# A change to a kernel

A Trainium2 kernel in Tile for eight cores. Each change is traced through the code before it is run; then its result is given, and at the end why.

## The inputs

From the reference program:

~~~python
D_MODEL = 1024
BATCH = 1
SEQ = 2048
DEPTH = 1
EXPAND = 2
D_INNER = EXPAND * D_MODEL
D_SB = D_INNER // 2
D_SSD = D_INNER - D_SB
SB_HEAD_DIM = 64
SB_HEADS = D_SB // SB_HEAD_DIM
SB_BLOCK = 128
SSD_HEAD_DIM = 64
SSD_HEADS = D_SSD // SSD_HEAD_DIM
SSD_GROUPS = 2
SSD_STATE = 128
SSD_CHUNK = 128
CONV_W = 4
CONV_DIM = D_SSD + 2 * SSD_GROUPS * SSD_STATE
D_IN_PROJ = 4 * D_SB + D_SSD + CONV_DIM + SSD_HEADS
EPS = 1e-6
kernel_name = "hymba_stickbreaking_ssd_layer"
_drawn_inputs = setup_float32
def setup_float32(seed: int = 0) -> dict:
    key = jax.random.key(0)
    ks = jax.random.split(key, 14)
    f32 = jnp.float32
    x = jax.random.normal(ks[0], (BATCH, SEQ, D_MODEL), f32)
    norm_w = 1.0 + 0.02 * jax.random.normal(ks[1], (DEPTH, D_MODEL), f32)
    w_in = jax.random.normal(ks[2], (DEPTH, D_MODEL, D_IN_PROJ), f32) * D_MODEL ** -0.5
    q_norm_w = 1.0 + 0.02 * jax.random.normal(ks[3], (DEPTH, SB_HEAD_DIM), f32)
    k_norm_w = 1.0 + 0.02 * jax.random.normal(ks[4], (DEPTH, SB_HEAD_DIM), f32)
    conv_w = jax.random.normal(ks[5], (DEPTH, CONV_W, CONV_DIM), f32) * CONV_W ** -0.5
    conv_b = 0.01 * jax.random.normal(ks[6], (DEPTH, CONV_DIM), f32)
    u = jax.random.uniform(ks[7], (DEPTH, SSD_HEADS), f32)
    dt0 = jnp.exp(u * (math.log(0.1) - math.log(0.001)) + math.log(0.001))
    dt_bias = dt0 + jnp.log(-jnp.expm1(-dt0))
    A_log = jnp.log(jax.random.uniform(ks[8], (DEPTH, SSD_HEADS), f32, minval=1.0, maxval=16.0))
    D_skip = 1.0 + 0.02 * jax.random.normal(ks[9], (DEPTH, SSD_HEADS), f32)
    sb_norm_w = 1.0 + 0.02 * jax.random.normal(ks[10], (DEPTH, D_SB), f32)
    ssd_norm_w = 1.0 + 0.02 * jax.random.normal(ks[11], (DEPTH, D_SSD), f32)
    w_out = jax.random.normal(ks[12], (DEPTH, D_INNER, D_MODEL), f32) * D_INNER ** -0.5
    return {"x": x, "norm_w": norm_w, "w_in": w_in, "q_norm_w": q_norm_w,
            "k_norm_w": k_norm_w, "conv_w": conv_w, "conv_b": conv_b,
            "dt_bias": dt_bias, "A_log": A_log, "D_skip": D_skip,
            "sb_norm_w": sb_norm_w, "ssd_norm_w": ssd_norm_w, "w_out": w_out}
def setup_float32(seed=0):
    import zlib
    import numpy as np
    out = dict(_drawn_inputs(seed))
    spreads = {}
    factors = {'q_norm_w': 8.0,
     'k_norm_w': 8.0,
     'conv_b': 7.279,
     'D_skip': 7.032,
     'sb_norm_w': 5.843,
     'ssd_norm_w': 5.686}
    for name, (base, spread) in spreads.items():
        noise = np.random.default_rng([zlib.crc32(name.encode()), seed]).standard_normal(out[name].shape)
        drawn = base * np.exp(spread * noise) if base else spread * noise
        out[name] = __import__('jax').numpy.asarray(drawn.astype(out[name].dtype))
    for name, factor in factors.items():
        out[name] = (out[name] * factor).astype(out[name].dtype)
    return out
def setup_inputs():
    return {k: jnp.asarray(v).astype(jnp.bfloat16) for k, v in setup_float32(0).items()}
~~~

## The kernel

This version passes the check below. Parts that the changes do not touch are left out, as marked.

~~~python
from concourse import bass, mybir
F32 = mybir.dt.float32
BF = mybir.dt.bfloat16
AF = mybir.ActivationFunctionType
ALU = mybir.AluOpType
AX = mybir.AxisListType
EPS = 1e-6
NEG = -29952.0
def input_shard_spec():
    return {}
def hi16(ap):
    names = " ".join("abcd"[i] for i in range(len(ap.shape) - 2))
    v = ap.bitcast(BF)
    return v.rearrange(f"p {names} (f two) -> p {names} f two", two=2)[..., 1]
def kernel(tc, ins, outs):
    nc = tc.nc
    x, w_in, w_out, out = ins["x"], ins["w_in"], ins["w_out"], outs[0]
    PS = bass.MemoryType.PSUM
# ... lines 19 to 35 stand in the diff
        xo = st[:, 0]
        nc.sync.dma_start(out=xo[:, 0, :], in_=x[0, bass.ds(pid * 128, 128), :])
        nc.scalar.dma_start(out=xo[:, 1, :], in_=x[0, bass.ds(pid_act * 128 + 1024, 128), :])
        xr = per.tile([128, 2, 1024], BF, name="xr")
        ident = cst.tile([128, 128], BF, name="ident")
# ... lines 41 to 46 left out
        W1 = per.tile([128, 8, 386], BF, name="W1", tag="W1", bufs=1)
        W2 = per.tile([128, 8, 256], BF, name="W2", tag="W2", bufs=1)
        W3 = per.tile([128, 8, 384], BF, name="W3", tag="W3", bufs=1)
# ... lines 50 to 57 left out
        hp = cst.tile([128, 3, 2], BF, name="hp")
        cw = cst.tile([128, 3, 5], BF, name="cw")
        onw = cst.tile([128, 16], BF, name="onw")
# ... lines 61 to 63 left out
        def late_loads(behind):
# ... lines 65 to 80 left out
            ld.append(nc.sync.dma_start(out=onw[:, 0:8], in_=ins["sb_norm_w"][0, :].rearrange("(k p) -> p k", p=128)))
            ld.append(nc.sync.dma_start(out=onw[:, 8:16], in_=ins["ssd_norm_w"][0, :].rearrange("(k p) -> p k", p=128)))
            for i in ld:
                tc.add_manual_dep(i.ins, behind.ins.name, mybir.DependencyInfo(mybir.DependencyClass.Sync, mybir.DependencyReason.DATA), reason="behind the all-gather")
        hT = [per.tile([128, 8, 8, 128], BF, name=f"hT{p}", tag="big", bufs=2) for p in range(2)]
# ... lines 86 to 92 stand in the diff
            nc.vector.tensor_scalar(out=hn[:], in0=xo[:, p, :], scalar1=rx[:], scalar2=None, op0=ALU.mult)
            tpp = mmt("tpx", BF)
            for k in range(8):
                nc.tensor.transpose(tpp[:, k * 128:(k + 1) * 128], hn[:, k * 128:(k + 1) * 128], ident[:])
            hw = nc.vector.tensor_tensor(out=hown[p], in0=tpp[:].rearrange("p (k t) -> p k t", k=8),
                                         in1=nw[:].unsqueeze(2).to_broadcast([128, 8, 128]), op=ALU.mult)
            with tc.collective(replica_groups=groups, shared_outs=[hT[p][:]], sems=1) as cc:
                (rs,) = cc.sems
                inc = cc.remote_dma_broadcast_einops(hT[p][:].rearrange("p r k t -> p r (k t)"), st[:, 1, p, :], remote_sem=rs, repeat="R p f -> S p R f")
# ... lines 102 to 115 left out
        sdmask = cst.tile([128, 128], BF, name="sdmask")
# ... lines 117 to 121 left out
        triu = cst.tile([128, 128], BF, name="triu")
# ... lines 123 to 127 left out
        v = per.tile([128, 16, 128], BF, name="v")
        dtr = per.tile([128, 16, 2], F32, name="dtr")
        wqk = cst.tile([128, 1], F32, name="wqk")
        nc.vector.tensor_scalar(out=wqk[:], in0=qkw[:, 0:1], scalar1=qkw[:, 1:2], scalar2=0.125, op0=ALU.mult, op1=ALU.mult)
        def proj_qkv(T):
# ... lines 133 to 151 stand in the diff
            qf = qn[:].rearrange("p a b -> p (a b)")
            nc.tensor.transpose(tq[:, 0:128], qf[:, 0:128], ident[:])
            nc.tensor.transpose(tq[:, 128:256], qf[:, 128:256], ident[:])
            sl = slice(T * 128, T * 128 + 128)
            for h in range(2):
                hs = slice(64 * h, 64 * h + 64)
                nc.vector.tensor_scalar(out=qz[h][hs, sl], in0=tq[hs, 0:128], scalar1=wqk[hs, :], scalar2=None, op0=ALU.mult)
            nc.scalar.copy(kT[:, sl], tq[:, 128:256])
# ... lines 160 to 165 stand in the diff
            if q4 == 0:
                dgs[i] = spp.tile([128, 4, 128], BF, name="dg", tag="dg", bufs=2)
                for t in range(4):
                    nc.vector.tensor_scalar(out=dgs[i][:, t, :], in0=ident[:], scalar1=cwf[:, i, t:t + 1], scalar2=None, op0=ALU.mult)
            acc = mmt("pc")
            for k in range(8):
                nc.tensor.matmul(acc[:], lhsT=W3[:, k, i * 128:(i + 1) * 128], rhs=hT[q4 // 2][:, 4 * (q4 % 2):4 * (q4 % 2) + 4, k, :], start=(k == 0), stop=(k == 7))
            u = spp.tile([128, 516], BF, name="U", tag="U", bufs=3)
            if q4 == 0:
                nc.vector.memset(u[:, 0:3], 0.0)
            else:
                nc.vector.tensor_copy(u[:, 0:3], U[i, q4 - 1][:, 512:515])
            nc.scalar.copy(u[:, 3:515], acc[:])
            U[i, q4] = u
        def conv(i, q4):
# ... lines 181 to 187 stand in the diff
            for k in range(8):
# ... lines 189 to 210 stand in the diff
            def __init__(self, u, Q, j1, h):
                self.u, self.Q, self.j1, self.h = u, Q, j1, h
# ... lines 213 to 219 stand in the diff
                for a in range(2):
                    j, off = self.j1 - a, self.offs[a]
                    n = 512 - off
                    z = mmt("z", tag=f"z{self.u % 2}", bufs=2)
# ... lines 224 to 230 stand in the diff
                self.out = None
                self.Y = [None, self.S[0]]
                if self.diag:
                    last = self.j1 % 4 == 1
                    if last:
                        self.Y[0] = Yd[Q, h]
                        self.Y[1] = self.grow(Yd[Q, h], self.S[0])
# ... lines 238 to 249 stand in the diff
            def second(self):
                for a in range(2):
                    z, S, Y = self.z[a], self.S[a], self.Y[a]
                    n = S.shape[1]
                    nc.tensor.matmul(z[:, 0:n], lhsT=ntri[:], rhs=hi16(S), start=False, stop=True, skip_group_check=True)
                    if Y is not None:
                        nc.tensor.matmul(z[:, n - Y.shape[1]:n], lhsT=nones[:], rhs=hi16(Y), start=False, stop=True, skip_group_check=True)
                    j = self.j1 - a
                    nc.vector.tensor_tensor(out=evw(self.Q, j // 4, self.h, j % 4)[0], in0=z[:, 0:n], in1=S, op=ALU.subtract)
        def carry(Q, J, Ys):
            cs = mmt("cs", tag="cs", bufs=1)
            for h in range(2):
                for i in range(4):
                    nc.tensor.matmul(cs[:, h * 4 + i:h * 4 + i + 1], lhsT=hi16(Ys[h][:, i * 128:(i + 1) * 128]), rhs=ones[:, 0:1], start=True, stop=True)
            if J == 2 * Q:
                G[Q] = cst.tile([128, 6, 8], F32, name=f"R{Q}")
# ... lines 266 to 352 stand in the diff
            with tc.collective(replica_groups=groups, shared_outs=[dst], sems=1) as cc:
                (rs,) = cc.sems
                inc = cc.remote_dma_broadcast_einops(dst, gsend[:], remote_sem=rs, rearrange="R p S f -> S p R f")
                cc.wait_inc(rs, inc, acquire=[dst])
        def send4(i, g, Q):
# ... lines 358 to 395 stand in the diff
        dAh = lat.tile([128, 32], BF, name="dAh")
        dAl = lat.tile([128, 32], BF, name="dAl")
        acs = lat.tile([128, 32], F32, name="acs")
        ea = lat.tile([128, 16, 2], F32, name="ea")
        de = lat.tile([128, 16, 2], F32, name="de")
        dec = lat.tile([128, 16, 2], F32, name="dec")
        diagD = cst.tile([128, 128], BF, name="diagD")
# ... lines 403 to 409 stand in the diff
            nc.vector.tensor_copy(dAh[:], fl(dA))
            nc.vector.tensor_tensor(out=dAl[:], in0=fl(dA), in1=dAh[:], op=ALU.subtract)
            a1 = mmt("a1", tag="cs", bufs=1)
            nc.tensor.matmul(a1[:, 0:32], lhsT=triuf[:], rhs=fl(dA), start=True, stop=True)
            a2 = mmt("a2")
            nc.tensor.matmul(a2[:, 0:32], lhsT=onesf[:], rhs=fl(dA), start=True, stop=True)
# ... lines 416 to 492 stand in the diff
            sp = mmt("ssg", tag="cs", bufs=1)
            for s in range(8):
                nc.tensor.matmul(sp[:, 0:1], lhsT=sq[:, s, :, :], rhs=ones[:, 0:1], start=(s == 0), stop=(s == 7))
            ss = cst.tile([128, 1], F32, name=f"ss{i}{p}")
            nc.vector.tensor_copy(ss[:], sp[:, 0:1])
# ... lines 498 to 500 left out
        def rnorm_q(Q):
            p, q = divmod(Q, 2)
            hs = slice(64 * q, 64 * q + 64)
            sq = lat.tile([128, 8, 64], BF, name="sqq", tag="sqg", bufs=1)
            nc.vector.tensor_tensor(out=sq[:], in0=grecv[0][p][:, :, q, :], in1=grecv[0][p][:, :, q, :], op=ALU.mult)
            sp = mmt("ssg", tag="cs", bufs=1)
# ... lines 507 to 513 left out
        def share(ob, Q0, nq, ns):
# ... lines 515 to 519 left out
            with tc.collective(replica_groups=groups, shared_outs=[dst], sems=1) as cc:
                (rs,) = cc.sems
                inc = cc.remote_dma_broadcast_einops(dst, ob[P, ns], remote_sem=rs, repeat="R p f -> S p R f")
# ... lines 523 to 525 left out
                hs = slice(64 * (q0 + q), 64 * (q0 + q) + 64)
                nc.sync.dma_start(out=out[0, Q * 512:Q * 512 + 512, ns].rearrange("(s t) d -> t s d", t=64), in_=ofull[hs, :, ns])
        shared = {}
        NS = [slice(0, 512), slice(512, 1024)]
        def half_ssd(p):
# ... lines 531 to 537 stand in the diff
            return t
        def half_sb(p, t):
# ... lines 540 to 546 stand in the diff
            share(ob, 2 * p, 2, slice(0, 1024))
        def half_sb_q(Q, t, ob):
            p, q = divmod(Q, 2)
# ... lines 550 to 580 stand in the diff
~~~

## The check

Each version is built for the chip and then run in the instruction-level simulator with its race detector on. The run must end, and the outputs must be finite and agree with the reference within bounds. A version can fail by a data race, a semaphore race, a deadlock, NaN or inf, wrong values, a read of memory that it has not written, or a refusal by the build. The simulator fills memory that was never written with NaN and refuses most reads of bytes that still belong to an earlier tile. Tile gives a tile its slot at its first write; tiles of one tag take their slots in the order in which the code first writes them, while other ready work may be reordered; a deadlock over slots is found when the kernel is built. The race detector takes semaphore waits and drains, with what follows from them, as order. Queue order serves between TensorE's matmuls and transposes, except in the row-tile case below; on another engine it does not order a compute instruction's write after an earlier compute instruction's read, whatever the distance. It also counts as data races, when nothing orders them, two engines on one PSUM bank and 32-partition quadrant, reads included; two matmuls from different row tiles of one tiling mode into one bank and quadrant; and two Pool instructions in which different Q7 cores both read or both write the same 16 partitions, the cores being counted from each operand's start partition. A wait on an engine's compute instruction covers its earlier compute instructions. Most reads of SBUF or PSUM bytes last written under another tensor's name are refused, padding included.

## Change 1, to the kernel above

~~~diff
--- before.py
+++ after.py
@@ -19,17 +19,16 @@
     groups = [list(range(8))]
     pid = nc.sync.partition_id()
     pid_act = nc.scalar.partition_id()
-    NoSync = mybir.DependencyInfo(mybir.DependencyClass.NoSync, mybir.DependencyReason.DATA)
-    def after(inst, prev):
-        tc.add_manual_dep(inst.ins, prev.ins.name, NoSync, reason="table order")
     from contextlib import ExitStack
     es = ExitStack()
     with es, nc.allow_non_contiguous_dma(reason="small parameter loads"):
         cst = es.enter_context(tc.tile_pool(name="cst", bufs=1))
         per = es.enter_context(tc.tile_pool(name="per", bufs=1))
         ps = es.enter_context(tc.tile_pool(name="ps", bufs=1, space=PS))
-        early = ExitStack()
-        spp = early.enter_context(tc.tile_pool(name="spp", bufs=1))
+        spp = es.enter_context(tc.tile_pool(name="spp", bufs=1))
+        lat = spp
+        def k2(name, shape, dt=F32):
+            return spp.tile(shape, dt, name=name, tag="k2", bufs=8)
         def mmt(name, dt=F32, tag="mm", bufs=2):
             return ps.tile([128, 512 if dt == F32 else 1024], dt, name=name, tag=tag, bufs=bufs)
         st = per.tile([128, 2, 2, 1024], BF, name="st", tag="st", bufs=1)
@@ -86,7 +85,7 @@
         hown = [st[:, 1, p, :].rearrange("p (k t) -> p k t", k=8) for p in range(2)]
         for p in range(2):
             ssx = cst.tile([128, 1], F32, name=f"ssx{p}")
-            hn = spp.tile([128, 1024], BF, name="hn", tag="hn", bufs=2)
+            hn = k2("hn", [128, 1024], BF)
             nc.scalar.activation(hn[:], xo[:, p, :], AF.Square, accum_out=ssx[:])
             rx = cst.tile([128, 1], F32, name=f"rx{p}")
             rsq(rx[:], ssx[:], 1.0 / 1024, 1)
@@ -133,19 +132,19 @@
             acc = mmt("pqkv")
             for k in range(8):
                 nc.tensor.matmul(acc[:, 0:386], lhsT=h_tile(T, k), rhs=W1[:, k, :], start=(k == 0), stop=(k == 7))
-            raw = spp.tile([128, 4, 64], F32, name="raw", tag="raw", bufs=3)
-            rf = raw[:].rearrange("p a b -> p (a b)")
+            rs_ = k2("raw", [128, 2, 4, 64])
+            raw, sq = rs_[:, 0], rs_[:, 1]
+            rf = raw.rearrange("p a b -> p (a b)")
             nc.scalar.copy(rf, acc[:, 0:256])
             nc.scalar.copy(v[:, T, :], acc[:, 256:384])
             nc.vector.tensor_tensor(out=dtr[:, T, :], in0=acc[:, 384:386], in1=hp[:, 0, :], op=ALU.add)
-            sq = spp.tile([128, 4, 64], F32, name="sq", tag="sq", bufs=2)
-            nc.scalar.activation(sq[:].rearrange("p a b -> p (a b)"), rf, AF.Square)
+            nc.scalar.activation(sq.rearrange("p a b -> p (a b)"), rf, AF.Square)
             ss = cst.tile([128, 4], F32, name="ssq", tag="ssq", bufs=4)
-            nc.vector.tensor_reduce(ss[:], sq[:], axis=AX.X, op=ALU.add)
+            nc.vector.tensor_reduce(ss[:], sq, axis=AX.X, op=ALU.add)
             rq = cst.tile([128, 4], F32, name="rq", tag="rq", bufs=4)
             rsq(rq[:], ss[:], 1.0 / 64, 4)
             qn = spp.tile([128, 4, 64], BF, name="qn", tag="qn", bufs=3)
-            nc.vector.tensor_tensor(out=qn[:], in0=raw[:], in1=rq[:].unsqueeze(2).to_broadcast([128, 4, 64]), op=ALU.mult)
+            nc.vector.tensor_tensor(out=qn[:], in0=raw, in1=rq[:].unsqueeze(2).to_broadcast([128, 4, 64]), op=ALU.mult)
             return qn
         def turn_qk(T, qn):
             tq = mmt("tq", BF, tag="tp", bufs=1)
@@ -160,6 +159,7 @@
         xbc = [per.tile([128, 2048], BF, name=f"xbc{i}") for i in range(3)]
         cwf = cst.tile([128, 3, 5], F32, name="cwf")
         nc.vector.tensor_copy(cwf[:], cw[:])
+        nc.vector.tensor_scalar(out=cwf[:, :, 4:5], in0=cwf[:, :, 4:5], scalar1=0.5, scalar2=None, op0=ALU.mult)
         dgs = {}
         U = {}
         def proj_xbc(i, q4):
@@ -181,7 +181,7 @@
             cv = mmt("cv")
             for t in range(4):
                 nc.tensor.matmul(cv[:], lhsT=dgs[i][:, t, :], rhs=U[i, q4][:, t:t + 512], start=(t == 0), stop=(t == 3))
-            nc.scalar.activation(xbc[i][:, 512 * q4:512 * q4 + 512], cv[:], AF.Identity, bias=cwf[:, i, 4:5])
+            nc.scalar.activation(xbc[i][:, 512 * q4:512 * q4 + 512], cv[:], AF.Identity, bias=cwf[:, i, 4:5], scale=0.5)
         zh = per.tile([128, 16, 256], BF, name="zh", tag="st", bufs=1)
         def proj_z(T):
             acc = mmt("pz")
@@ -189,22 +189,22 @@
                 nc.tensor.matmul(acc[:, 0:256], lhsT=h_tile(T, k), rhs=W2[:, k, :], start=(k == 0), stop=(k == 7))
             nc.vector.tensor_scalar(out=zh[:, T, :], in0=acc[:, 0:256], scalar1=0.5, scalar2=None, op0=ALU.mult)
         Et = {}
-        e3 = per.tile([128, 6, 2048], BF, name="e3", tag="e3", bufs=1)
-        for Q in range(4):
+        def alloc_e(Q):
+            if Q == 3:
+                e3 = per.tile([128, 6, 2048], BF, name="e3", tag="e3", bufs=1)
             for J in range(Q + 1):
                 for h in range(2):
                     if J == Q:
-                        Et[Q, J, h] = per.tile([128, 1280], BF, name=f"E{Q}{J}{h}")[:]
+                        Et[Q, J, h] = per.tile([128, 1280], BF, name=f"E{Q}{J}{h}", tag="Ed", bufs=4)[:]
                     elif Q == 3:
                         Et[Q, J, h] = e3[:, 2 * J + h, :]
                     else:
-                        Et[Q, J, h] = per.tile([128, 2048], BF, name=f"E{Q}{J}{h}")[:]
+                        Et[Q, J, h] = per.tile([128, 2048], BF, name=f"E{Q}{J}{h}", tag="Eo", bufs=4)[:]
         DOFF = [0, 512, 896, 1152]
         def evw(Q, J, h, b):
             if J == Q:
                 return Et[Q, J, h][:, DOFF[b]:DOFF[b] + 512 - 128 * b], 128 * b
             return Et[Q, J, h][:, 512 * b:512 * b + 512], 0
-        last_sp = [None]
         G = {}
         Yd = {}
         class Step:
@@ -213,7 +213,7 @@
                 self.diag = j1 >= 4 * Q
                 self.offs = [max(0, 128 * (j - 4 * Q)) for j in (j1, j1 - 1)]
             def first(self):
-                S = spp.tile([128, 1024], F32, name="S", tag="S", bufs=5)
+                S = spp.tile([128, 1024], F32, name="S", tag="S", bufs=4)
                 self.z, self.S = [], []
                 at = 0
                 Q, h = self.Q, self.h
@@ -224,7 +224,7 @@
                     nc.tensor.matmul(z[:, 0:n], lhsT=kT[:, j * 128:(j + 1) * 128], rhs=qz[h][:, Q * 512 + off:Q * 512 + 512], start=True, stop=True)
                     if self.diag:
                         nc.tensor.matmul(z[:, 0:128], lhsT=ident[:], rhs=sbmask[:], start=False, stop=True, skip_group_check=True)
-                    last_sp[0] = nc.scalar.activation(S[:, at:at + n], z[:, 0:n], AF.Softplus)
+                    nc.scalar.activation(S[:, at:at + n], z[:, 0:n], AF.Softplus)
                     self.z.append(z)
                     self.S.append(S[:, at:at + n])
                     at += n
@@ -238,12 +238,12 @@
                     if not last or Q > 0:
                         self.out = Yd[Q, h] = self.grow(self.Y[1], self.S[1])
                 elif self.j1 > 1:
-                    Y = spp.tile([128, 512], F32, name="Y", tag="Y", bufs=5)
+                    Y = k2("Y", [128, 512])
                     nc.gpsimd.tensor_tensor(out=Y[:], in0=self.S[0], in1=self.S[1], op=ALU.add)
                     self.out = Y[:]
             def grow(self, Y, S):
                 n = S.shape[1]
-                Y2 = spp.tile([128, 512], F32, name="Y", tag="Y", bufs=5)
+                Y2 = k2("Y", [128, 512])
                 nc.gpsimd.tensor_copy(Y2[:, 0:128], S[:, 0:128])
                 nc.gpsimd.tensor_tensor(out=Y2[:, 128:n], in0=Y, in1=S[:, 128:n], op=ALU.add)
                 return Y2[:, 0:n]
@@ -266,87 +266,16 @@
                 nc.vector.tensor_copy(G[Q][:, J - 1, :], cs[:, 0:8])
             else:
                 nc.vector.tensor_tensor(out=G[Q][:, J - 1, :], in0=cs[:, 0:8], in1=G[Q][:, J, :], op=ALU.add)
-        dts = per.tile([128, 32], F32, name="dts")
-        waiting = []
-        def qkv_piece(T):
-            waiting.append((T, proj_qkv(T)))
-            if len(waiting) > 2:
-                turn_qk(*waiting.pop(0))
-        conv_wait = []
-        def xbc_piece(i, q4):
-            proj_xbc(i, q4)
-            conv_wait.append((i, q4))
-        fill = [(1.7, lambda T=T: qkv_piece(T), T) for T in range(4, 8)]
-        xb = [(i, q4) for i in range(3) for q4 in range(4)]
-        def add_xbc(n):
-            for _ in range(n):
-                i, q4 = xb.pop(0)
-                fill.append((2.1, lambda i=i, q4=q4: xbc_piece(i, q4), None))
-                if conv_lag:
-                    ci = conv_lag.pop(0)
-                    fill.append((1.05, lambda ci=ci: conv(*ci), None))
-                conv_lag.append((i, q4))
-        conv_lag = []
-        for T in range(8, 16):
-            fill.append((1.7, lambda T=T: qkv_piece(T), T))
-            add_xbc(1)
-        add_xbc(4)
-        fill.append((1.05, lambda: conv(*conv_lag[0]), None))
-        for T in range(16):
-            fill.append((1.06, lambda T=T: proj_z(T), None))
-        def need_tiles(T1):
-            while any(f[2] is not None and f[2] <= T1 for f in fill):
-                fill.pop(0)[1]()
-            while waiting and waiting[0][0] <= T1:
-                turn_qk(*waiting.pop(0))
-        NSTEP = 1.9
-        with tc.manual_schedule(engines={mybir.EngineType.PE}):
-            for T in range(4):
-                qkv_piece(T)
-            steps = []
-            u = 0
-            for Q in range(4):
-                for j1 in range(4 * Q + 3, 0, -2):
-                    for h in range(2):
-                        steps.append(Step(u, Q, j1, h))
-                        u += 1
-            need_tiles(3)
-            steps[0].first()
-            credit = 0.0
-            pend = []
-            for u, st_ in enumerate(steps):
-                credit += NSTEP
-                while fill and credit > 0:
-                    c, f, _ = fill.pop(0)
-                    f()
-                    credit -= c
-                if u + 1 < len(steps):
-                    nx = steps[u + 1]
-                    if nx.Q != st_.Q:
-                        need_tiles(4 * nx.Q + 3)
-                        if nx.Q == 3:
-                            last_sp[0] = nc.scalar.activation(dts[:], dtr[:].rearrange("p a b -> p (a b)"), AF.Softplus)
-                    nx.first()
-                st_.second()
-                for c in pend:
-                    carry(*c)
-                pend = []
-                Q, J = st_.Q, st_.j1 // 2
-                if st_.h == 1 and 0 < J <= 2 * Q:
-                    pend.append((Q, J, [steps[u - 1].out, st_.out]))
-            for c, f, _ in fill:
-                f()
-        early.close()
-        lat = es.enter_context(tc.tile_pool(name="lat", bufs=1, reuse_waits="tile"))
-        def actx(*a, **kw):
-            r = nc.scalar.activation(*a, **kw)
-            after(r, last_sp[0])
-            return r
         def gates(Q):
             z4 = zh[:, 4 * Q:4 * Q + 4, :]
-            th = lat.tile([128, 4, 256], BF, name="th", tag="th", bufs=2)
-            actx(th[:], z4, AF.Tanh)
+            th = k2("th", [128, 4, 256], BF)
+            nc.scalar.activation(th[:], z4, AF.Tanh)
             nc.vector.scalar_tensor_tensor(out=z4, in0=th[:], scalar=1.0, in1=z4, op0=ALU.add, op1=ALU.mult)
+        def silu_xbc(i, hf):
+            xb = xbc[i][:, 1024 * hf:1024 * hf + 1024]
+            th = k2("th", [128, 1024], BF)
+            nc.scalar.activation(th[:], xb, AF.Tanh)
+            nc.vector.scalar_tensor_tensor(out=xb, in0=th[:], scalar=1.0, in1=xb, op0=ALU.add, op1=ALU.mult)
         grecv = [[lat.tile([128, 8, 2, 64], BF, name=f"gr{i}{p}") for p in range(2)] for i in range(2)]
         def exchange(i, Q, gsend):
             dst = grecv[i][Q // 2][:, :, Q % 2, :]
@@ -358,38 +287,47 @@
             tp = mmt("tg", BF, tag="tp", bufs=1)
             for a in range(4):
                 nc.tensor.transpose(tp[:, a * 128:(a + 1) * 128], g[:, a, :], ident[:])
-            gsend = lat.tile([128, 8, 64], BF, name="gs", tag="gs", bufs=3)
+            gsend = lat.tile([128, 8, 64], BF, name="gs", tag="gs", bufs=2)
             nc.vector.tensor_copy(gsend[:].rearrange("p a b -> p (a b)"), tp[:, 0:512])
             exchange(i, Q, gsend)
-        def attn_B(Q):
-            acc = lat.tile([128, 4, 2, 64], F32, name="oacc", tag="oacc", bufs=2)
+        oacc, Gq = {}, {}
+        def exp_g(Q):
             if Q > 0:
-                Gq = cst.tile([128, 6, 2, 4], F32, name=f"G{Q}")
-                actx(Gq[:, 0:2 * Q].rearrange("p a b c -> p (a b c)"), G[Q][:, 0:2 * Q, :].rearrange("p a b -> p (a b)"), AF.Exp, scale=-1.0)
-            for J in range(Q, -1, -1):
+                Gq[Q] = cst.tile([128, 6, 2, 4], F32, name=f"G{Q}")
+                nc.scalar.activation(Gq[Q][:, 0:2 * Q].rearrange("p a b c -> p (a b c)"), G[Q][:, 0:2 * Q, :].rearrange("p a b -> p (a b)"), AF.Exp, scale=-1.0)
+        def exp_e(Q, J, h):
+            E = Et[Q, J, h]
+            nc.scalar.activation(E, E, AF.Exp)
+        def pv(Q, J, half):
+            o = mmt("o")
+            ov = o[:].rearrange("p (i h d) -> p i h d", i=4, h=2)
+            for i in range(4):
                 for h in range(2):
-                    E = Et[Q, J, h]
-                    actx(E, E, AF.Exp)
-                for half in ([(0, 1, 2, 3)] if J == Q else [(2, 3), (0, 1)]):
-                    o = mmt("o", tag="z0", bufs=2)
-                    ov = o[:].rearrange("p (i h d) -> p i h d", i=4, h=2)
-                    for i in range(4):
-                        for h in range(2):
-                            bs = [b for b in half if J < Q or b <= i]
-                            for n, b in enumerate(bs):
-                                e, off = evw(Q, J, h, b)
-                                nc.tensor.matmul(ov[:, i, h, :], lhsT=e[:, i * 128 - off:i * 128 - off + 128], rhs=v[:, 4 * J + b, 64 * h:64 * h + 64],
-                                                 start=(n == 0), stop=(n == len(bs) - 1))
-                    if J == Q:
-                        nc.vector.tensor_copy(acc[:], ov)
-                    else:
-                        tmp = lat.tile([128, 4, 2, 64], F32, name="otmp", tag="otmp", bufs=2)
-                        gb = Gq[:, 2 * J + half[0] // 2, :, :].rearrange("p h i -> p i h").unsqueeze(3).to_broadcast([128, 4, 2, 64])
-                        nc.vector.tensor_tensor(out=tmp[:], in0=ov, in1=gb, op=ALU.mult)
-                        nc.gpsimd.tensor_tensor(out=acc[:], in0=acc[:], in1=tmp[:], op=ALU.add)
+                    bs = [b for b in half if J < Q or b <= i]
+                    for n, b in enumerate(bs):
+                        e, off = evw(Q, J, h, b)
+                        nc.tensor.matmul(ov[:, i, h, :], lhsT=e[:, i * 128 - off:i * 128 - off + 128], rhs=v[:, 4 * J + b, 64 * h:64 * h + 64],
+                                         start=(n == 0), stop=(n == len(bs) - 1))
+            if J == Q:
+                oacc[Q] = lat.tile([128, 4, 2, 64], F32, name="oacc", tag="oacc", bufs=2)
+                nc.vector.tensor_copy(oacc[Q][:], ov)
+            else:
+                acc = oacc[Q]
+                tmp = k2("otmp", [128, 4, 2, 64])
+                gb = Gq[Q][:, 2 * J + half[0] // 2, :, :].rearrange("p h i -> p i h").unsqueeze(3).to_broadcast([128, 4, 2, 64])
+                nc.vector.tensor_tensor(out=tmp[:], in0=ov, in1=gb, op=ALU.mult)
+                nc.gpsimd.tensor_tensor(out=acc[:], in0=acc[:], in1=tmp[:], op=ALU.add)
+        def pv_list(Q):
+            r = [(0.9, lambda: pv(Q, Q, (0, 1, 2, 3)))]
+            for J in range(Q - 1, -1, -1):
+                for half in ((2, 3), (0, 1)):
+                    r.append((0.6, lambda J=J, half=half: pv(Q, J, half)))
+            return r
+        def attn_end(Q):
             g = lat.tile([128, 4, 128], BF, name="gsb", tag="g", bufs=2)
-            nc.vector.tensor_tensor(out=g[:], in0=acc[:].rearrange("p i h d -> p i (h d)"), in1=zh[:, 4 * Q:4 * Q + 4, 0:128], op=ALU.mult)
-            send4(0, g, Q)
+            nc.vector.tensor_tensor(out=g[:], in0=oacc[Q][:].rearrange("p i h d -> p i (h d)"), in1=zh[:, 4 * Q:4 * Q + 4, 0:128], op=ALU.mult)
+            return lambda: send4(0, g, Q)
+        dts = per.tile([128, 32], F32, name="dts")
         ab = cst.tile([128, 2], F32, name="ab")
         dtb = dts[:].rearrange("p (a b) -> p a b", b=2)
         dA = lat.tile([128, 16, 2], F32, name="dA")
@@ -403,7 +341,7 @@
         state = lat.tile([128, 128], F32, name="state")
         fl = lambda t: t[:].rearrange("p a b -> p (a b)")
         def ssd_setup():
-            actx(ab[:], hp[:, 1, :], AF.Exp)
+            nc.scalar.activation(ab[:], hp[:, 1, :], AF.Exp)
             nab = cst.tile([128, 2], F32, name="nab")
             nc.vector.tensor_scalar(out=nab[:], in0=ab[:], scalar1=-1.0, scalar2=None, op0=ALU.mult)
             nc.vector.tensor_tensor(out=dA[:], in0=dtb, in1=nab[:].unsqueeze(1).to_broadcast([128, 16, 2]), op=ALU.mult)
@@ -416,77 +354,100 @@
             nc.vector.tensor_copy(acs[:], a1[:, 0:32])
             dd = lat.tile([128, 32], F32, name="dd")
             nc.vector.tensor_tensor(out=dd[:], in0=a2[:, 0:32], in1=acs[:], op=ALU.subtract)
-            actx(fl(de), dd[:], AF.Exp)
-            actx(fl(ea), acs[:], AF.Exp)
-            actx(fl(dec), a2[:, 0:32], AF.Exp)
+            nc.scalar.activation(fl(de), dd[:], AF.Exp)
+            nc.scalar.activation(fl(ea), acs[:], AF.Exp)
+            nc.scalar.activation(fl(dec), a2[:, 0:32], AF.Exp)
             for h in range(2):
                 hsl = slice(64 * h, 64 * h + 64)
                 nc.vector.tensor_scalar(out=diagD[:, hsl], in0=ident[:, hsl], scalar1=hp[:, 2, h:h + 1], scalar2=None, op0=ALU.mult)
             nc.vector.memset(state[:], 0.0)
-        def ssd4(c0):
-            yd = mmt("yd", tag="z1", bufs=2)
-            yo = mmt("yo", tag="z1", bufs=2)
-            for c2 in (c0, c0 + 2):
-                ar = mmt("ar")
-                for a in range(4):
-                    ch = c2 * 2 + a
-                    sl = ar[:, a * 128:(a + 1) * 128]
-                    nc.tensor.matmul(sl, lhsT=dAh[:, ch:ch + 1].to_broadcast([128, 128]), rhs=triu[:], start=True, stop=False)
-                    nc.tensor.matmul(sl, lhsT=dAl[:, ch:ch + 1].to_broadcast([128, 128]), rhs=triu[:], start=False, stop=False)
-                    nc.tensor.matmul(sl, lhsT=ident[:], rhs=sdmask[:], start=False, stop=True)
-                seg = lat.tile([128, 4, 128], F32, name="seg", tag="seg", bufs=1)
-                nc.vector.tensor_tensor(out=seg[:], in0=ar[:].rearrange("p (a t) -> p a t", a=4), in1=acs[:, c2 * 2:c2 * 2 + 4].unsqueeze(2).to_broadcast([128, 4, 128]), op=ALU.subtract)
-                L = lat.tile([128, 2, 2, 128], BF, name="L", tag="L", bufs=2)
-                actx(L[:].rearrange("p c h t -> p (c h t)"), seg[:].rearrange("p a t -> p (a t)"), AF.Exp)
-                cb = mmt("cb")
-                for a in range(2):
-                    cs = slice((c2 + a) * 128, (c2 + a) * 128 + 128)
-                    nc.tensor.matmul(cb[:, a * 128:a * 128 + 128], lhsT=xbc[1][:, cs], rhs=xbc[2][:, cs], start=True, stop=True)
-                wt = lat.tile([128, 2, 2, 128], BF, name="wt", tag="wt", bufs=2)
-                nc.vector.tensor_tensor(out=wt[:], in0=cb[:, 0:256].rearrange("p (c t) -> p c t", c=2).unsqueeze(2).to_broadcast([128, 2, 2, 128]), in1=L[:], op=ALU.mult)
-                for a in range(2):
-                    c = c2 + a
-                    ci = c - c0
-                    cs = slice(c * 128, c * 128 + 128)
-                    tp = mmt("tx", BF, tag="tp", bufs=1)
-                    nc.tensor.transpose(tp[:, 0:128], xbc[0][:, cs], ident[:])
-                    nc.tensor.transpose(tp[:, 128:256], xbc[1][:, cs], ident[:])
-                    xdt = lat.tile([128, 2, 64], BF, name="xdt", tag="xdt", bufs=2)
-                    nc.vector.tensor_tensor(out=xdt[:], in0=tp[:, 0:128].rearrange("p (h d) -> p h d", h=2), in1=dtb[:, c, :].unsqueeze(2).to_broadcast([128, 2, 64]), op=ALU.mult)
-                    bt = lat.tile([128, 128], BF, name="bt", tag="bt", bufs=2)
-                    nc.scalar.copy(bt[:], tp[:, 128:256])
-                    xde = lat.tile([128, 2, 64], BF, name="xde", tag="xde", bufs=2)
-                    nc.gpsimd.tensor_tensor(out=xde[:], in0=xdt[:], in1=de[:, c, :].unsqueeze(2).to_broadcast([128, 2, 64]), op=ALU.mult)
-                    y = yd[:, ci * 128:ci * 128 + 128]
-                    nc.tensor.matmul(y, lhsT=xbc[0][:, cs], rhs=diagD[:], start=True, stop=True)
+        Lt, wts, xds = {}, {}, {}
+        La = [per.tile([128, 4, 2, 2, 128], BF, name=f"L{i}", tag=f"W{1 + 2 * i}", bufs=1) for i in range(0)]
+        def ssd_seg(p2):
+            c2 = 2 * p2
+            if p2 % 4 == 0:
+                La.append(per.tile([128, 4, 2, 2, 128], BF, name=f"L{p2 // 4}", tag=("W1", "W3")[p2 // 4], bufs=1))
+            ar = mmt("ar")
+            for a in range(4):
+                ch = c2 * 2 + a
+                sl = ar[:, a * 128:(a + 1) * 128]
+                nc.tensor.matmul(sl, lhsT=dAh[:, ch:ch + 1].to_broadcast([128, 128]), rhs=triu[:], start=True, stop=False)
+                nc.tensor.matmul(sl, lhsT=dAl[:, ch:ch + 1].to_broadcast([128, 128]), rhs=triu[:], start=False, stop=False)
+                nc.tensor.matmul(sl, lhsT=ident[:], rhs=sdmask[:], start=False, stop=True)
+            seg = k2("seg", [128, 4, 128])
+            nc.vector.tensor_tensor(out=seg[:], in0=ar[:].rearrange("p (a t) -> p a t", a=4), in1=acs[:, c2 * 2:c2 * 2 + 4].unsqueeze(2).to_broadcast([128, 4, 128]), op=ALU.subtract)
+            Lt[p2] = La[p2 // 4][:, p2 % 4], seg
+        def ssd_exp(p2):
+            L, seg = Lt[p2]
+            nc.scalar.activation(L.rearrange("p c h t -> p (c h t)"), seg[:].rearrange("p a t -> p (a t)"), AF.Exp)
+        def ssd_a(p2):
+            cb = mmt("cb")
+            for a in range(2):
+                cs = slice((2 * p2 + a) * 128, (2 * p2 + a) * 128 + 128)
+                nc.tensor.matmul(cb[:, a * 128:a * 128 + 128], lhsT=xbc[1][:, cs], rhs=xbc[2][:, cs], start=True, stop=True)
+            wt = lat.tile([128, 2, 2, 128], BF, name="wt", tag="wt", bufs=2)
+            nc.vector.tensor_tensor(out=wt[:], in0=cb[:, 0:256].rearrange("p (c t) -> p c t", c=2).unsqueeze(2).to_broadcast([128, 2, 2, 128]), in1=Lt[p2][0], op=ALU.mult)
+            tp = mmt("tx", BF, tag="tp", bufs=1)
+            for a in range(2):
+                cs = slice((2 * p2 + a) * 128, (2 * p2 + a) * 128 + 128)
+                nc.tensor.transpose(tp[:, a * 128:a * 128 + 128], xbc[0][:, cs], ident[:])
+                nc.tensor.transpose(tp[:, 256 + a * 128:384 + a * 128], xbc[1][:, cs], ident[:])
+            dt2 = dtb[:, 2 * p2:2 * p2 + 2, :].rearrange("p a b -> p (a b)").unsqueeze(2).to_broadcast([128, 4, 64])
+            de2 = de[:, 2 * p2:2 * p2 + 2, :].rearrange("p a b -> p (a b)").unsqueeze(2).to_broadcast([128, 4, 64])
+            xdt = lat.tile([128, 4, 64], BF, name="xdt", tag="xdt", bufs=2)
+            nc.vector.tensor_tensor(out=xdt[:], in0=tp[:, 0:256].rearrange("p (h d) -> p h d", d=64), in1=dt2, op=ALU.mult)
+            bt = lat.tile([128, 256], BF, name="bt", tag="bt", bufs=2)
+            nc.scalar.copy(bt[:], tp[:, 256:512])
+            xde = lat.tile([128, 4, 64], BF, name="xde", tag="xde", bufs=2)
+            nc.gpsimd.tensor_tensor(out=xde[:], in0=xdt[:], in1=de2, op=ALU.mult)
+            wts[p2] = wt, xdt, bt, xde
+        gss = {}
+        def ssd_b(p2):
+            wt, xdt, bt, xde = wts[p2]
+            yy = mmt("yy")
+            yd, yo = yy[:, 0:256], yy[:, 256:512]
+            for a in range(2):
+                c = 2 * p2 + a
+                cs = slice(c * 128, c * 128 + 128)
+                y = yd[:, a * 128:a * 128 + 128]
+                nc.tensor.matmul(y, lhsT=xbc[0][:, cs], rhs=diagD[:], start=True, stop=True)
+                for h in range(2):
+                    nc.tensor.matmul(y[:, 64 * h:64 * h + 64], lhsT=wt[:, a, h, :], rhs=xdt[:, 2 * a + h, :], start=False, stop=True, skip_group_check=True)
+            st = mmt("st", tag="cs", bufs=1)
+            for a in range(2):
+                if 2 * p2 + a < 15:
+                    nc.tensor.matmul(st[:, a * 128:a * 128 + 128], lhsT=bt[:, a * 128:a * 128 + 128], rhs=xde[:, 2 * a:2 * a + 2, :].rearrange("p h d -> p (h d)"), start=True, stop=True)
+            for a in range(2):
+                c = 2 * p2 + a
+                stb = lat.tile([128, 128], BF, name="stb", tag="stb", bufs=4)
+                nc.vector.tensor_copy(stb[:], state[:])
+                cs = slice(c * 128, c * 128 + 128)
+                nc.tensor.matmul(yo[:, a * 128:a * 128 + 128], lhsT=xbc[2][:, cs], rhs=stb[:], start=True, stop=True)
+                if c < 15:
                     for h in range(2):
-                        nc.tensor.matmul(y[:, 64 * h:64 * h + 64], lhsT=wt[:, a, h, :], rhs=xdt[:, h, :], start=False, stop=True, skip_group_check=True)
-                    stb = lat.tile([128, 128], BF, name="stb", tag="stb", bufs=2)
-                    nc.scalar.copy(stb[:], state[:])
-                    nc.tensor.matmul(yo[:, ci * 128:ci * 128 + 128], lhsT=xbc[2][:, cs], rhs=stb[:], start=True, stop=True)
-                    if c < 15:
-                        st = mmt("st")
-                        nc.tensor.matmul(st[:, 0:128], lhsT=bt[:], rhs=xde[:].rearrange("p h d -> p (h d)"), start=True, stop=True)
-                        for h in range(2):
-                            hsl = slice(64 * h, 64 * h + 64)
-                            nc.vector.scalar_tensor_tensor(out=state[:, hsl], in0=state[:, hsl], scalar=dec[:, c, h:h + 1], in1=st[:, hsl], op0=ALU.mult, op1=ALU.add)
-            y1 = lat.tile([128, 8, 64], F32, name="y1", tag="f2", bufs=1)
-            nc.vector.tensor_tensor(out=y1[:], in0=yo[:].rearrange("p (a d) -> p a d", d=64), in1=ea[:, c0:c0 + 4, :].rearrange("p a b -> p (a b)").unsqueeze(2).to_broadcast([128, 8, 64]), op=ALU.mult)
+                        hsl = slice(64 * h, 64 * h + 64)
+                        nc.vector.scalar_tensor_tensor(out=state[:, hsl], in0=state[:, hsl], scalar=dec[:, c, h:h + 1], in1=st[:, a * 128 + 64 * h:a * 128 + 64 * h + 64], op0=ALU.mult, op1=ALU.add)
+            c2 = 2 * p2
+            y1 = k2("y1", [128, 4, 64])
             y1f = y1[:].rearrange("p a d -> p (a d)")
-            nc.vector.tensor_tensor(out=y1f, in0=yd[:], in1=y1f, op=ALU.add)
-            g = lat.tile([128, 4, 128], BF, name="gssd", tag="g", bufs=2)
-            nc.vector.tensor_tensor(out=g[:], in0=y1[:].rearrange("p (a h) d -> p a (h d)", h=2), in1=zh[:, c0:c0 + 4, 128:256], op=ALU.mult)
-            send4(1, g, c0 // 4)
+            nc.vector.tensor_tensor(out=y1[:], in0=yo.rearrange("p (a d) -> p a d", d=64), in1=ea[:, c2:c2 + 2, :].rearrange("p a b -> p (a b)").unsqueeze(2).to_broadcast([128, 4, 64]), op=ALU.mult)
+            nc.vector.tensor_tensor(out=y1f, in0=yd, in1=y1f, op=ALU.add)
+            Q, half = divmod(p2, 2)
+            if half == 0:
+                gss[Q] = lat.tile([128, 4, 128], BF, name="gssd", tag="g", bufs=2)
+            g = gss[Q][:, 2 * half:2 * half + 2, :]
+            nc.vector.tensor_tensor(out=g, in0=y1f.rearrange("p (a b) -> p a b", a=2), in1=zh[:, c2:c2 + 2, 128:256], op=ALU.mult)
         wo = [None, None]
         def load_wo():
             for i in range(2):
                 wo[i] = per.tile([128, 8, 1024], BF, name=f"wo{i}", tag="big", bufs=2)
-            for m in range(16):
+            for m in (*range(8, 16), *range(8)):
                 w = wo[m // 8][:, m % 8, :]
                 nc.sync.dma_start(out=w, in_=w_out[0, m * 128:(m + 1) * 128, :])
-            for m in range(16):
-                w = wo[m // 8][:, m % 8, :]
-                nc.vector.tensor_scalar(out=w, in0=w, scalar1=onw[:, m:m + 1], scalar2=None, op0=ALU.mult)
+        def scale_wo(i):
+            for m in range(8):
+                w = wo[i][:, m, :]
+                nc.vector.tensor_scalar(out=w, in0=w, scalar1=onw[:, 8 * i + m:8 * i + m + 1], scalar2=None, op0=ALU.mult)
         def rnorm(i, p):
             sq = lat.tile([128, 8, 2, 64], BF, name="sqg", tag="sqg", bufs=1)
             nc.vector.tensor_tensor(out=sq[:], in0=grecv[i][p][:], in1=grecv[i][p][:], op=ALU.mult)
@@ -531,7 +492,7 @@
             r = rnorm(1, p)
             t = per.tile([128, 1024], F32, name=f"ot{p}", tag=f"W{3 - p}", bufs=1)
             for ns in NS:
-                op = mmt("op", tag="z1", bufs=2)
+                op = mmt("op", tag="mm", bufs=2)
                 for s in range(8):
                     nc.tensor.matmul(op[:], lhsT=grecv[1][p][:, s, :, :], rhs=wo[1][:, s, ns], start=(s == 0), stop=(s == 7))
                 nc.vector.scalar_tensor_tensor(out=t[:, ns], in0=op[:], scalar=r[:], in1=xr[:, p, ns], op0=ALU.mult, op1=ALU.add)
@@ -540,7 +501,7 @@
             r = rnorm(0, p)
             ob = obs[:, p, :]
             for ns in NS:
-                op = mmt("op", tag="z1", bufs=2)
+                op = mmt("op", tag="mm", bufs=2)
                 for s in range(8):
                     nc.tensor.matmul(op[:], lhsT=grecv[0][p][:, s, :, :], rhs=wo[0][:, s, ns], start=(s == 0), stop=(s == 7))
                 nc.vector.scalar_tensor_tensor(out=ob[:, ns], in0=op[:], scalar=r[:], in1=t[:, ns], op0=ALU.mult, op1=ALU.add)
@@ -550,31 +511,150 @@
             hs = slice(64 * q, 64 * q + 64)
             r = rnorm_q(Q)
             for ns in NS:
-                op = mmt("op", tag="z1", bufs=2)
+                op = mmt("op", tag="mm", bufs=2)
                 for s in range(8):
                     nc.tensor.matmul(op[hs, :], lhsT=grecv[0][p][:, s, q, :], rhs=wo[0][:, s, ns], start=(s == 0), stop=(s == 7))
                 nc.vector.scalar_tensor_tensor(out=ob[hs, ns], in0=op[hs, :], scalar=r[hs, :], in1=t[hs, ns], op0=ALU.mult, op1=ALU.add)
                 share(ob, Q, 1, ns)
-        for i in range(3):
-            last_silu = actx(xbc[i][:], xbc[i][:], AF.Silu)
-        last_sp[0] = last_silu
-        load_wo()
-        ssd_setup()
-        gates(0)
-        ssd4(0)
-        gates(3)
-        attn_B(3)
-        gates(1)
-        ssd4(4)
-        gates(2)
-        attn_B(2)
-        ssd4(8)
-        t0 = half_ssd(0)
-        ssd4(12)
-        t1 = half_ssd(1)
-        obs = per.tile([128, 2, 1024], BF, name="obs", tag="W1", bufs=1)
-        half_sb(1, t1)
-        attn_B(1)
-        half_sb_q(1, t0, obs[:, 0, :])
-        attn_B(0)
-        half_sb_q(0, t0, obs[:, 0, :])
+        fill = []
+        credit = [0.0]
+        tq_wait, cv_wait = [], []
+        def pull(budget):
+            credit[0] += budget
+            while fill and credit[0] > 0:
+                c, f = fill.pop(0)
+                f()
+                credit[0] -= c
+            credit[0] = min(credit[0], 0.0)
+        def drain():
+            while fill:
+                fill.pop(0)[1]()
+            credit[0] = 0.0
+        def qkv_piece(T):
+            tq_wait.append((T, proj_qkv(T)))
+            if len(tq_wait) > 2:
+                turn_qk(*tq_wait.pop(0))
+        def turn_next():
+            if tq_wait:
+                turn_qk(*tq_wait.pop(0))
+        def xbc_piece(i, q4):
+            proj_xbc(i, q4)
+            if cv_wait:
+                fill.insert(0, (1.05, lambda c=cv_wait.pop(0): conv(*c)))
+            cv_wait.append((i, q4))
+        u0 = [0]
+        STEP = 1.9
+        def attend(Q):
+            alloc_e(Q)
+            steps = []
+            for j1 in range(4 * Q + 3, 0, -2):
+                for h in range(2):
+                    steps.append(Step(u0[0], Q, j1, h))
+                    u0[0] += 1
+            steps[0].first()
+            pend = None
+            for u, sp in enumerate(steps):
+                pull(STEP)
+                if u + 1 < len(steps):
+                    steps[u + 1].first()
+                sp.second()
+                if pend:
+                    carry(*pend)
+                    pend = None
+                J = sp.j1 // 2
+                if sp.h == 1 and 0 < J <= 2 * Q:
+                    pend = (Q, J, [steps[u - 1].out, sp.out])
+            if pend:
+                carry(*pend)
+        def exps(Q, J):
+            for h in range(2):
+                exp_e(Q, J, h)
+                pull(1.15 if J == Q else 1.8)
+        with tc.manual_schedule(engines={mybir.EngineType.PE, mybir.EngineType.Activation}):
+            for T in range(8):
+                qkv_piece(T)
+            xb = [(i, q4) for i in range(3) for q4 in range(4)]
+            for T in range(8, 16):
+                fill.append((1.7, lambda T=T: qkv_piece(T)))
+                if T == 8:
+                    fill.append((0.1, lambda: 0))
+            xf = [(2.1, lambda c=c: xbc_piece(*c)) for c in xb]
+            fill += [xf[0], (0.15, turn_next), xf[1], (0.15, turn_next)] + xf[2:]
+            fill.append((1.05, lambda: conv(*cv_wait.pop(0))))
+            fill += [(1.06, lambda T=T: proj_z(T)) for T in range(16)]
+            attend(1)
+            exp_g(1)
+            exps(1, 1)
+            exps(1, 0)
+            while tq_wait:
+                fill.pop(0)[1]()
+            fill[0:0] = pv_list(1)
+            nc.scalar.activation(dts[:], dtr[:].rearrange("p a b -> p (a b)"), AF.Softplus)
+            attend(3)
+            while len(fill) > 16:
+                fill.pop(0)[1]()
+            exp_g(3)
+            exps(3, 3)
+            for hf in range(2):
+                for i in (1, 2, 0):
+                    silu_xbc(i, hf)
+                    pull(0.95)
+            ssd_setup()
+            pvs = pv_list(3)
+            fill[0:0] = pvs[0:1]
+            for J in (2, 1, 0):
+                for p2 in range((2 - J) * 3, min(8, (2 - J) * 3 + 3)):
+                    ssd_seg(p2)
+                exps(3, J)
+                for p2 in range((2 - J) * 3, min(8, (2 - J) * 3 + 3)):
+                    ssd_exp(p2)
+                    pull(0.5)
+                fill[0:0] = pvs[5 - 2 * J:7 - 2 * J]
+            for Q in (1, 3):
+                drain()
+                gates(Q)
+            for Q in (0, 2):
+                gates(Q)
+            load_wo()
+            ends = {}
+            fill.append((0.0, lambda: ends.update({1: attn_end(1)})))
+            fill.append((0.0, lambda: ends.update({3: attn_end(3)})))
+            for p2 in range(8):
+                fill.append((0.55, lambda p2=p2: ssd_a(p2)))
+                if p2 == 1:
+                    fill.append((0.3, lambda: ends[1]()))
+                if p2 == 2:
+                    fill.append((0.3, lambda: ends[3]()))
+                if p2 > 0:
+                    fill.append((0.75, lambda p2=p2: ssd_b(p2 - 1)))
+                    if p2 > 1 and p2 % 2 == 1:
+                        fill.append((0.3, lambda p2=p2: send4(1, gss[p2 // 2 - 1], p2 // 2 - 1)))
+            fill.append((0.75, lambda: ssd_b(7)))
+            fill.append((0.0, lambda: scale_wo(1)))
+            fill.append((0.0, lambda: scale_wo(0)))
+            attend(2)
+            drain()
+            send4(1, gss[3], 3)
+            exp_g(2)
+            ts = {}
+            fill.append((4.5, lambda: ts.update({0: half_ssd(0)})))
+            pvs = pv_list(2)
+            exps(2, 2)
+            fill[0:0] = pvs[0:1]
+            exps(2, 1)
+            fill += pvs[1:3]
+            exps(2, 0)
+            fill += pvs[3:5]
+            fill.append((4.5, lambda: ts.update({1: half_ssd(1)})))
+            drain()
+            obs = per.tile([128, 2, 1024], BF, name="obs", tag="W1", bufs=1)
+            ends[2] = attn_end(2)
+            fill.append((0.3, lambda: ends[2]()))
+            fill.append((4.5, lambda: half_sb_q(1, ts[0], obs[:, 0, :])))
+            attend(0)
+            exps(0, 0)
+            drain()
+            pv(0, 0, (0, 1, 2, 3))
+            attn_end(0)()
+            half_sb(1, ts[1])
+            half_sb_q(0, ts[0], obs[:, 0, :])
~~~

### Trace

1. The hunks in order:
 - Setup: `after` and the `early` stack go. `lat = spp`, and `k2` is a shared tag with 8 slots.
 - hn, raw with sq, Y, th, otmp, seg and y1 move to `k2`.
 - The conv bias and scale are halved, and Silu becomes `silu_xbc` with Tanh.
 - The E tiles outside `e3` move to tags `Ed` and `Eo` (4 slots each). S goes from 5 slots to 4.
 - The old schedule (`need_tiles`, `qkv_piece`, `steps`) is removed.
 - `attn_B` becomes `exp_e`/`pv`/`attn_end`. `ssd4` becomes `ssd_seg`/`ssd_exp`/`ssd_a`/`ssd_b`, with L on tags W1 and W3.
 - `op` moves from `z1` to `mm`. `load_wo` is split from `scale_wo`.
 - A new driver orders the work as attend(1), attend(3), attend(2), attend(0), with PE and Activation in manual order.

2. `k2` sizes. raw with sq is 2·4·64·4 = 2048 bytes. Y, seg and otmp are 512·4 = 2048, hn and th are 1024·2 = 2048, and y1 is 1024. The tag is 8·2048 = 16 KiB. PSUM tags are mm 2, tp 1, cs 1, z0 2 and z1 2, which is 8 banks, the whole of PSUM. Both fit their own limits. A full SBUF total cannot be formed because allocations are left out.

3. Slots of `k2`: can eight be held at once by tiles that wait on later PE work? On the diagonal, with step (j1=5, h1) pending, the two outs of j1=7 and the grown and out tiles of both j1=5 heads make 6. The old outs are released by `second()`, which precedes any need for a ninth. raw tiles release by DVE, ACT and Pool work, with no later PE work. In the SSD part three seg tiles are held while otmp passes through on DVE and Pool. No cycle appears.

4. E slots. Q1 takes two `Ed` and two `Eo`. Q3 takes two `Ed` and `e3`. Q2 needs two `Ed` and four `Eo`, so Q1 must be freed. `fill[0:0] = pv_list(1)` is consumed during attend(3) or by `while len(fill) > 16`, before attend(2). That closes.

5. Halved conv. xbc holds half of the conv result a, that is a/2 with bias/2. `(th + 1.0) * xb` with th = tanh(a/2) gives a·sigmoid(a), which is Silu. The values agree.

6. W tags. L0 on W1 is 4·2·2·128·2 = 4096 bytes against 6176, and L1 on W3 is 4096 against 6144. L0 is first written by `ssd_exp(0)`, after every qkv piece. `ot0` on W3 follows `ssd_a(7)`, and `obs` on W1 follows later still. These close.

7. `g` slots (2). They are first written as g1, g3, gss0, gss1 and so on. `ends[1]` precedes `ssd_b(0)`, and `ends[3]` precedes `ssd_b(2)`. A slot is free each time.

8. The start of the new driver. `for T in range(8): qkv_piece(T)`, where the piece does `tq_wait.append((T, proj_qkv(T)))` and then `if len(tq_wait) > 2: turn_qk(*tq_wait.pop(0))`.
 - T=0: length 1, no turn. T=1: length 2, no turn.
 - T=2: length 3, turns tile 0. T=4: turns tile 2.
 - T=7: turns tile 5. Tiles 6 and 7 stay in `tq_wait`.
The only printed writes of a tile's columns are in `turn_qk`: `nc.scalar.copy(kT[:, sl], tq[:, 128:256])` and the `qz[h][hs, sl]` write, with `sl = slice(T * 128, T * 128 + 128)`. So kT is written in columns 0 to 767 only.

9. Does anything turn tiles 6 and 7 before attend(1)? The next lines only append to `fill`; `fill.append((0.1, lambda: 0))` does nothing, and `turn_next` is only queued. `attend(1)` calls `alloc_e(1)`, builds the steps from `range(4 * Q + 3, 0, -2)`, so j1 = 7, 5, 3, 1, and then calls `steps[0].first()` before any `pull`.

10. In `first()` with Q=1, j1=7, a=0: j=7, off=128·(7−4)=384, n=128. The matmul has `lhsT=kT[:, j * 128:(j + 1) * 128]`, columns 896 to 1023, and `rhs=qz[h][:, Q * 512 + off:Q * 512 + 512]`, also columns 896 to 1023. With a=1, j=6 reads kT columns 768 to 895. Neither tile has been turned at that place in the program.

11. Could Tile move the turn ahead? Dependencies follow trace order, so the later `turn_qk(7)` is a write after this read, and PE is in manual order as well. The first `pull(STEP)` runs qkv piece 8, which turns tile 6 only after `steps[0].first()`; tile 7 follows with piece 9. The removed code had `need_tiles(3)` before `steps[0].first()`, flushing `waiting` up to tile 3. No such flush for tile 7 stands in the new driver.

12. Could a left-out line have filled kT? The allocation and any fill of kT and qz are not printed. qz needs zeros in the other head's 64 partitions, so a fill of qz is plausible, but nothing printed needs one for kT, which `turn_qk` writes on all 128 partitions. On the printed lines kT columns 768 to 1023 are unwritten. If `kT` and `qz` were both filled on all partitions, the scores would instead be finite and wrong.

13. Remaining places. In attend(3), `while tq_wait: fill.pop(0)[1]()` runs pieces up to 15 and the two `turn_next` entries, so all sixteen tiles are turned and dtr is complete before the Softplus into dts. Convs finish before `while len(fill) > 16` leaves only the z pieces. `op` on `mm` shares two slots in order.

14. Weighing. The first step of attend(1) reads kT tiles 7 and 6 before their only printed writer, on every schedule. No build-time slot cycle was found ahead of it. The forecast is a read of never-written memory; NaN in the scores would be its consequence, and wrong values the outcome only if an unseen line fills kT.

Verdict before the run: it reads memory that it has not written, or goes out of bounds (chance of passing: 4 in 100).

### Result

The version read memory that it had not written, or went out of bounds.

~~~text
concourse.bass_interp.WorkerFailure: Worker process crashed during simulation: 1 (exit code 1), 2 (exit code 1), 3 (exit code 1), 4 (exit code 1), 5 (exit code 1), 6 (exit code 1), 7 (exit code 1), 8 (exit code 1)
Worker 1 raised RuntimeError: Attempt to read data for sbuf tensor kT_229 (id: 37) accessed memory that's uninitialized
(The other workers' errors are in this exception's `raised`, and on stderr.)
~~~

## Trying a fix

Steps 8 to 11 found this. The message's `kT_229` is `kT`; 229 and id 37 name the tensor, not a column. Tiles 6 and 7 must be turned before `steps[0].first()` of `attend(1)`; the caller is the place, since later attends follow completed turns.

~~~diff
--- before.py
+++ after.py
@@ -583,4 +583,6 @@
             fill.append((1.05, lambda: conv(*cv_wait.pop(0))))
             fill += [(1.06, lambda T=T: proj_z(T)) for T in range(16)]
+            while tq_wait:
+                turn_next()
             attend(1)
             exp_g(1)
~~~

Both waiting tiles are written before the first score matmul. Pieces 8 to 15 then turn tiles 8 to 13, and the two queued `turn_next` entries take 14 and 15. The budgets up to `exps(1, 0)` sum to 21.1, enough to run all of these, so an empty queue leaves no projection behind. No space is added. The rewritten SSD part and the shared slots run for the first time, so a hidden second fault is the main risk. Chance of passing: 77 in 100.

The patched version passed the check.

The run confirms that tiles 6 and 7, turned before `attend(1)`, end the unwritten read, and that the rest of the change passes; the patched version was not run on a chip. The patch cures the fault. No projection now stands between the last pieces and those two turns. The same loop inside `attend`, ahead of `steps[0].first()`, would also close it.

## Why change 1 failed

The rule that decides the case comes from the check and the message: a plain matmul's read of bytes that were never written is refused. The removed driver kept it by calling `need_tiles(3)` before its first step, which flushed the lag. A chip would be harmed too: by the code, the scores would be formed from whatever SBUF held. That is not run.

The trace in hindsight. The forecast was right. Steps 8 to 10 decided it. Step 13 is false in part: it puts `while tq_wait: fill.pop(0)[1]()` in attend(3) and has it run the pieces up to 15 and the two `turn_next` entries; the loop stands before `attend(3)`, and by the printed costs the pulls of `attend(1)` and of the two `exps` calls after it have already run them all, so the loop finds `tq_wait` empty. Its conclusion, that all sixteen tiles are turned before the Softplus into `dts`, holds. Step 12 left open whether a left-out line fills `kT`; the message settles that doubt. No second fault was named. The pass of the patched version shows that the slots of `k2`, the E tags and `g` reach no deadlock in that build.

To carry over. When a rewritten driver keeps a lagged queue, such as `len(tq_wait) > 2`, count which items are still waiting when the first consumer is issued, and check that the flush which the old driver made has a replacement.
